# A change to a kernel

A Trainium2 kernel in Tile. Each change is traced through the code before it is run; then its result is given, and at the end why.

## The inputs

From the reference program:

~~~python
D_MODEL = 1024
BATCH = 1
SEQ = 512
DEPTH = 2
CTX_LEN = 256
GRID_W = 64
N_BRANCHES = 3
NA_HEADS = 8
NA_HEAD_DIM = 64
NA_WIDTH = NA_HEADS * NA_HEAD_DIM
NA_WIN_H = 8
NA_WIN_W = 16
GM_GROUPS = 4
GM_CHUNK = 128
GM_GROUP_DIM = 128
GM_WIDTH = GM_GROUPS * GM_GROUP_DIM
MLA_HEADS = 8
MLA_Q_RANK = 256
MLA_KV_RANK = 128
MLA_NOPE = 64
MLA_ROPE = 32
MLA_V = 64
MLA_QK = MLA_NOPE + MLA_ROPE
ROPE_AXIS_PAIRS = MLA_ROPE // 4
ROPE_THETA = 10000.0
FFN_HIDDEN = 4 * D_MODEL
Q_BLOCK = 128
NORM_EPS = 1e-6
NEG_INF = -1e30
MOD_SCALE = 0.5
OFF_NA_K = 0
OFF_NA_V = OFF_NA_K + NA_WIDTH
OFF_MLA_CKV = OFF_NA_V + NA_WIDTH
OFF_MLA_KR = OFF_MLA_CKV + MLA_KV_RANK
N_CTX_COLS = OFF_MLA_KR + MLA_ROPE
OFF_NA_Q = N_CTX_COLS
OFF_GM_U = OFF_NA_Q + NA_WIDTH
OFF_GM_V = OFF_GM_U + GM_WIDTH
OFF_MLA_CQ = OFF_GM_V + GM_WIDTH
OFF_GATES = OFF_MLA_CQ + MLA_Q_RANK
N_IN_COLS = OFF_GATES + N_BRANCHES * D_MODEL
DEPTH_2 = 1
MEM_LEN = 256
HEAD_DIM = 64
EPS = 1e-6
SB_HEADS = 8
MEM_HEADS = 4
def setup_inputs(seed=0):
    out = dict(first_inputs(seed))
    for name, value in second_inputs(seed + 1).items():
        if name != "x":
            out[name + "_2"] = value
    return out
def setup_inputs(seed=0):
    import zlib
    import numpy as np
    out = dict(_drawn_inputs(seed))
    spreads = {}
    factors = {'ctx': 3.119,
     'g_norm1': 7.886,
     'g_norm2': 4.118,
     'na_q_gain': 8.0,
     'na_k_gain': 8.0,
     'na_rpb': 8.0,
     'gm_ln_g': 8.0,
     'gm_ln_b': 8.0,
     'gm_b_s': 8.0,
     'mla_cq_gain': 8.0,
     'mla_ckv_gain': 8.0,
     'mla_q_gain': 8.0,
     'mla_k_gain': 8.0,
     'g_mix_2': 6.493,
     'g_mem_2': 8.0,
     'g_q_dil_2': 8.0,
     'g_k_dil_2': 8.0,
     'g_q_mem_2': 8.0,
     'g_k_mem_2': 8.0,
     'b_gate_2': 53.937,
     'g_ffn_2': 64.0}
    for name, (base, spread) in spreads.items():
        noise = np.random.default_rng([zlib.crc32(name.encode()), seed]).standard_normal(out[name].shape)
        drawn = base * np.exp(spread * noise) if base else spread * noise
        out[name] = jnp.asarray(drawn.astype(out[name].dtype))
    for name, factor in factors.items():
        out[name] = (out[name] * factor).astype(out[name].dtype)
    return out
~~~

## The kernel

This version passes the check below. Parts that the changes do not touch are left out, as marked.

~~~python
from contextlib import ExitStack
import numpy as np
import concourse.bass as bass
import concourse.tile as tile
from concourse import mybir
import concourse._compat as _compat
def _warn_once_fixed(msg, *args, **kwargs):
    pass
_compat.warn_once_per_call_stack = _warn_once_fixed
_compat.log.warn_once_per_call_stack = _warn_once_fixed
try:
    import concourse.bass as _b
# ... lines 13 to 15 left out
FT = mybir.dt.float32
FR = mybir.dt.float32r
I32 = mybir.dt.int32
U32 = mybir.dt.uint32
AF = mybir.ActivationFunctionType
OP = mybir.AluOpType
AX = mybir.AxisListType
PSUM = bass.MemoryType.PSUM
P = 128
T = 512
C = 256
# ... lines 27 to 43 left out
def pack_tm(w, kk):
    K, W = w.shape
# ... lines 46 to 54 left out
class Vecs:
    def __init__(self):
        self.parts, self.off, self.n = [], {}, 0
# ... lines 58 to 66 left out
        return np.ascontiguousarray(np.concatenate(self.parts, axis=1))
class Net:
    def __init__(self, tc, es, ap, voff):
        self.tc, self.nc, self.ap, self.voff = tc, tc.nc, ap, voff
        self.es = es
        self.cpool = es.enter_context(tc.tile_pool(name="cst", bufs=1))
        self.wpool = es.enter_context(tc.tile_pool(name="wts", bufs=2))
        self.spool = es.enter_context(tc.tile_pool(name="sml", bufs=2))
        self.pd = es.enter_context(tc.tile_pool(name="pd", bufs=2, space=PSUM))
        self.pb = es.enter_context(tc.tile_pool(name="pb", bufs=3, space=PSUM))
        self.pg = es.enter_context(tc.tile_pool(name="pg", bufs=1, space=PSUM))
        nc = self.nc
        v = ap["vec"]
        self.npool = es.enter_context(tc.tile_pool(name="nrm", bufs=1))
        self.flip = self.turn = 0
        self.vec = self.cpool.tile([P, v.shape[1]], FT, name="vec")
        nc.sync.dma_start(self.vec, v)
        self.ident = self.v("ident")
        self.ones = self.v("ones")
# ... lines 86 to 88 left out
    def bank(self):
        return self.pb.tile([P, 512], FT, name="b")
# ... lines 91 to 105 left out
    def split(self, src, hi, lo, pool=False):
# ... lines 107 to 109 left out
    def diff(self, lo, src, hi, pool=False):
        (self.nc.gpsimd if pool else self.nc.vector).tensor_tensor(lo, src, hi, op=OP.subtract)
    def rsqrt(self, dst, ss, n, scale, rows=P):
# ... lines 113 to 116 left out
        V = nc.vector
        V.tensor_scalar(a, ss, scale, EPS, op0=OP.mult, op1=OP.add)
        V.tensor_scalar(t.bitcast(I32), a.bitcast(I32), 1, None, op0=OP.arith_shift_right)
# ... lines 120 to 125 left out
class Stream:
    def __init__(self, net, src, ahead):
        self.n, self.src, self.total = net, src, src.shape[0]
        self.pos = self.done = 0
        self.ahead = ahead
        self.tiles = {}
        self.pool_lo = False
    def _emit(self):
        net, nc, u = self.n, self.n.nc, self.done
# ... lines 135 to 143 left out
        net.split(w, hi, lo, pool=self.pool_lo)
# ... lines 145 to 158 left out
def gemm_fm(net, ws, m_n, kt, srcs, evac, bank=None):
    nc = net.nc
    bank = bank or net.any
    g = 1024 // (kt * P)
    for m in range(m_n):
        if m % g == 0:
            hi, lo = ws.get()
            hi = hi.rearrange("p (g k c) -> p g k c", g=g, k=kt)
            lo = lo.rearrange("p (g k c) -> p g k c", g=g, k=kt)
        ps = []
        for xh, xl, n in srcs:
            ps.append(bank()[:, :n])
        for (xh, xl, n), o in zip(srcs, ps):
            for k in range(kt):
                mm3(nc, o, hi[:, m % g, k], lo[:, m % g, k], xh[:, k], xl[:, k], k == 0, k == kt - 1)
        evac(m, ps)
def gemm_tm(net, ws, kt, kk, W, stat, widths, evac):
    nc = net.nc
    ps = [b[:, :w] for b, w in zip(net.banks(len(widths)), widths)]
# ... lines 178 to 191 left out
class SumSq:
    def __init__(self, net, n, pool=None):
        self.net, self.pool, self.n = net, pool or net.npool, n
        self.bufs = 2 if pool else 1
        self.acc = net.npool.tile([P, n], FT, name="sqa%d" % n)
# ... lines 197 to 203 left out
        nc.vector.tensor_tensor(self.acc, self.acc, sq, op=OP.add)
def norm_stat(net, pool, src, n, sq=None):
# ... lines 206 to 220 left out
    nc.tensor.matmul(bc, net.ones, dg, start=True, stop=True)
    return bc
def norm_apply(net, pool, src, n, A, B, hi, lo, bc, ks=range(8)):
# ... lines 224 to 238 left out
def norm_fm(net, pool, src, n, A, B, hi, lo, sq=None):
    norm_apply(net, pool, src, n, A, B, hi, lo, norm_stat(net, pool, src, n, sq))
class Mod:
    def __init__(self, net, ap, tiles, dst):
        self.net, self.ap, self.tiles, self.dst = net, ap, tiles, dst
        self.pos = 0
        self.pool = None
# ... lines 246 to 248 left out
        net, nc = self.net, self.net.nc
# ... lines 250 to 256 left out
    def step(self, n):
        net, nc = self.net, self.net.nc
        if self.pool is None:
            return
        for _ in range(n):
            if self.pos >= len(self.tiles):
                return
            l, j, both = self.tiles[self.pos]
            if self.pos % 2 == 0:
                self.w = self.pool.tile([P, 2, D], FT, name="mw", bufs=2)
                u = self.ap["modw"]
                nc.sync.dma_start(self.w, bass.AP(tensor=u.tensor, offset=u.offset + (l * 48 + j) * P * D,
                                                  ap=[[D, P], [P * D, 2], [1, D]]))
            for i in range(2 if both else 1):
                junk = self.pool.tile([P, D], FT, name="mj")
                nc.vector.tensor_tensor_reduce(out=junk, in0=self.w[:, self.pos % 2], in1=self.sb[i], scale=1.0,
                                               scalar=0.0, op0=OP.mult, op1=OP.add,
                                               accum_out=self.dst[i][l][:, j:j + 1])
            self.pos += 1
    def derive(self, l, which, i, out_a, g):
        net, nc = self.net, self.net.nc
# ... lines 278 to 284 left out
class Pipe:
    def __init__(self, net, pool):
        self.net, self.pool = net, pool
    def softmax(self, src, W, bias, scale):
        net, nc = self.net, self.net.nc
# ... lines 290 to 292 left out
        if bias is not None:
            nc.vector.tensor_tensor_reduce(out=p, in0=src, in1=bias, scale=1.0, scalar=-3e38, op0=OP.add, op1=OP.max,
                                           accum_out=mx)
            src = p
# ... lines 297 to 299 left out
        nc.scalar.activation(p, src, AF.Exp, bias=mx, scale=scale, accum_out=sm)
        return p, sm
    def norm(self, p, sm, i):
        net, nc = self.net, self.net.nc
# ... lines 304 to 308 left out
    def trans(self, p, W):
        net, nc = self.net, self.net.nc
        nb = W // P
        pT = self.pool.tile([P, 6, P], FT, name="pT", bufs=4)
        for a in range(0, nb, 4):
# ... lines 314 to 317 left out
            dst = pT[:, a:e].rearrange("p a b -> p (a b)")
# ... lines 319 to 341 left out
class Block1:
    def __init__(self, net, ws, l, h, nq, y, mod):
        self.net, self.ws, self.l, self.h, self.nq, self.y, self.mod = net, ws, l, h, nq, y, mod
        self.N = nq * P
        self.tc = net.tc
# ... lines 347 to 355 left out
        net, nc = self.net, self.net.nc
# ... lines 357 to 374 left out
    def na(self):
        net, nc, tc, l, ws, nq = self.net, self.net.nc, self.tc, self.l, self.ws, self.nq
        with ExitStack() as es:
            p1 = es.enter_context(tc.tile_pool(name="na1", bufs=1))
# ... lines 379 to 384 left out
            with tc.tile_pool(name="na2", bufs=1) as p2:
                raws = {}
                def evac_n(nm, n):
# ... lines 388 to 391 left out
                    def f(t, o):
# ... lines 393 to 395 left out
                        nc.vector.tensor_reduce(ss[:, t * 8:t * 8 + 8], sq.rearrange("p (h d) -> p h d", d=64),
                                                axis=AX.X, op=OP.add)
# ... lines 398 to 414 left out
                for nm in ("kraw", "qraw"):
                    raw = raws[nm][0]
                    n = 6 if nm == "kraw" else nq
                    for pr in range(4):
                        for a, e in ((0, 4), (4, n)):
# ... lines 420 to 428 left out
                            else:
                                nc.vector.tensor_scalar(qP[:64, 2 * pr, a * P:e * P], b[:64, :w], gqk[:64], None,
                                                        op0=OP.mult)
                                nc.scalar.activation(qP[64:, 2 * pr + 1, a * P:e * P], b[64:, :w], AF.Copy,
                                                     scale=gqk[64:])
# ... lines 434 to 485 left out
    def mla(self):
        net, nc, tc, l, ws, nq = self.net, self.net.nc, self.tc, self.l, self.ws, self.nq
        sc = 96.0 ** -0.5
        with ExitStack() as es:
            p1 = es.enter_context(tc.tile_pool(name="ml1", bufs=1))
# ... lines 491 to 501 left out
            G = nc.gpsimd
# ... lines 503 to 527 left out
            with tc.tile_pool(name="ml2", bufs=1) as p2:
# ... lines 529 to 560 left out
            for hf in range(2):
                MARK(nc, "mla-proj")
                with ExitStack() as e2:
# ... lines 564 to 567 left out
                    with tc.tile_pool(name="ml4", bufs=1) as p4:
# ... lines 569 to 611 left out
                        for hd in range(4):
                            for raw, dst, n in ((kraw, kT, 6), (qraw, qT, nq)):
                                for a, e in ((0, 4), (4, n)):
# ... lines 615 to 622 left out
                                    else:
                                        nc.scalar.activation(dst[:96, hd, a * P:e * P], b[:96, :w], AF.Copy,
                                                             scale=gcol[:, a // 4:a // 4 + 1])
# ... lines 626 to 654 left out
    def gm(self):
        net, nc, tc, l, ws, nq = self.net, self.net.nc, self.tc, self.l, self.ws, self.nq
        with ExitStack() as es:
            p1 = es.enter_context(tc.tile_pool(name="gm1", bufs=1))
            vg = p1.tile([P, 4, self.N], FT, name="vg")
            ug = p1.tile([P, 4, self.N], FT, name="ug")
# ... lines 661 to 692 left out
            for g in range(4):
                for a, e in ((0, 4), (4, nq)):
# ... lines 695 to 706 left out
                    if a == 0:
                        for bb in range(4):
                            src = y.rearrange("p (r b c) -> p b r c", b=4, r=8, c=16)[:, bb]
# ... lines 710 to 712 left out
def ffn(net, ws, srcs, hb, x, gt, pl, after, mod, sqs):
    nc = net.nc
    nt = 32 // hb
    N = sum(s[2] for s in srcs)
    for bk in range(nt):
        hid = [pl.tile([P, hb, N], FR, name=nm, bufs=2) for nm in ("hdh", "hdl")]
        def ev1(m, ps):
# ... lines 720 to 727 left out
            mod.step(2)
        gemm_fm(net, ws, hb, 8, srcs, ev1)
        hs, a = [], 0
        for s in srcs:
            hs.append((hid[0][:, :, a:a + s[2]], hid[1][:, :, a:a + s[2]], s[2]))
            a += s[2]
        def ev2(m, ps):
            for i, o in enumerate(ps):
                xt = x[i][:, m]
                if after is not None and bk == nt - 1 and i == 0:
                    after(m, o, gt[i][:, m:m + 1], xt)
                else:
                    nc.vector.scalar_tensor_tensor(xt, o, gt[i][:, m:m + 1], xt, op0=OP.mult, op1=OP.add)
                    if bk == nt - 1:
                        sqs[i].add(m, xt)
        gemm_fm(net, ws, 8, hb, hs, ev2)
def merge2(net, ws, br, srcs, ysrc, kt, N, dst, out, bias, tick):
    nc, tc = net.nc, net.tc
    g = 1024 // (kt * P)
    with tc.tile_pool(name="mg%d" % br, bufs=1) as pl:
        sig = {}
        prev = {}
        def gate(m, ps):
            s = pl.tile([P, N], FT, name="sig", bufs=g + 2)
            for i, o in enumerate(ps):
# ... lines 753 to 758 left out
            if br:
                t = pl.tile([P, N], FT, name="mprev", bufs=g + 2)
                nc.sync.dma_start(t, dst[:, m, :N])
                prev[m] = t
            tick()
        def prod(m, ps):
            s = sig.pop(m)
            for i, o in enumerate(ps):
# ... lines 767 to 771 left out
            if br < 2:
                nc.sync.dma_start(dst[:, m, :N], s)
            else:
                net.split(s, out[0][:, m], out[1][:, m])
        for mp in range(8 // g):
            gemm_fm(net, ws, g, 8, srcs, lambda m, ps: gate(g * mp + m, ps))
            gemm_fm(net, ws, g, kt, ysrc, lambda m, ps: prod(g * mp + m, ps))
def gates(net, ws, srcs, bias, pl, gsig, fill, tick):
    nc = net.nc
    cnt = [0]
    N = sum(q[2] for q in srcs)
    def bank():
        cnt[0] += 1
        return net.own() if cnt[0] <= fill or cnt[0] % 2 else net.bank()
    def ev(m, ps):
        s = pl.tile([P, N], FT, name="sig", bufs=2)
        for i, o in enumerate(ps):
# ... lines 789 to 795 left out
    gemm_fm(net, ws, 8, 8, srcs, ev, bank)
def prods(net, ws, br, gsig, ysrc, kt, N, dst, out):
    nc, tc = net.nc, net.tc
    with tc.tile_pool(name="mg%d" % br, bufs=1) as pl:
        ld = {}
        def load(m):
            if m < 8:
                ld[m] = [pl.tile([P, N], FT, name="msig", bufs=4)]
                nc.sync.dma_start(ld[m][0], gsig[:, m, :N])
                if br:
                    ld[m].append(pl.tile([P, N], FT, name="mprev", bufs=4))
                    nc.sync.dma_start(ld[m][1], dst[:, m, :N])
        def prod(m, ps):
# ... lines 809 to 811 left out
            for i, o in enumerate(ps):
# ... lines 813 to 816 left out
            if br < 2:
                nc.sync.dma_start(dst[:, m, :N], s)
# ... lines 819 to 822 left out
        gemm_fm(net, ws, 8, kt, ysrc, prod)
class Block2:
    def __init__(self, net, ws, h, y):
        self.net, self.ws, self.h, self.y, self.tc = net, ws, h, y, net.tc
    def stick(self):
        net, nc, tc, ws, h = self.net, self.net.nc, self.tc, self.ws, self.h
        with ExitStack() as es:
            p1 = es.enter_context(tc.tile_pool(name="sb1", bufs=1))
# ... lines 831 to 835 left out
            def evq(m, ps):
                nc.scalar.activation(qT[:, m], ps[0], AF.Copy, scale=0.125)
            def evk(m, ps):
                nc.scalar.copy(kP[:64, 2 * m], ps[0][:64])
                nc.vector.tensor_copy(kP[64:, 2 * m + 1], ps[0][64:])
            gemm_fm(net, ws, 4, 8, srcs, evq)
            gemm_fm(net, ws, 4, 8, srcs, evk)
            def evv(t, o):
                nc.scalar.copy(vtm[:, t], o)
# ... lines 845 to 848 left out
            p2 = es.enter_context(tc.tile_pool(name="sb2", bufs=1))
# ... lines 850 to 852 left out
            acc = {}
# ... lines 854 to 856 left out
            tc.keep_in_program_order(nc.scalar.preload_act_table_set("natural_log_exp_and_others"))
            def s1(i):
# ... lines 859 to 869 left out
                nc.scalar.copy(ex, z)
                nc.scalar.activation(e, e, AF.Exp, scale=-1.0)
# ... lines 872 to 875 left out
            def s2(i):
# ... lines 877 to 880 left out
                for s in range(2):
                    c = net.bank()[:, :w]
                    nc.tensor.matmul(c, trin, sp[:, s], start=True, stop=False)
                    if kt < 3:
                        nc.tensor.matmul(c[:, P:], onesn, acc[pr][:, s, (kt + 1) * P:], start=False, stop=False)
                    nc.tensor.matmul(c[:, :P], net.ident, mneg, start=False, stop=True)
                    nc.vector.tensor_tensor(ex[:, s], ex[:, s], c, op=OP.add)
                if kt == 3:
                    acc[pr] = p2.tile([P, 2, 512], FT, name="sacc", bufs=2)
                    nc.gpsimd.tensor_copy(acc[pr][:, :, 384:], sp)
                elif kt:
                    a = acc[pr]
# ... lines 893 to 896 left out
            def s3(i):
                pr, kt = units[i]
                if kt == 3:
                    os[pr] = net.bank()
# ... lines 901 to 919 left out
    def dil(self):
        net, nc, tc, ws, h = self.net, self.net.nc, self.tc, self.ws, self.h
        with ExitStack() as es:
            p1 = es.enter_context(tc.tile_pool(name="dl1", bufs=1))
# ... lines 924 to 929 left out
            with tc.tile_pool(name="dl2", bufs=1) as p2:
# ... lines 931 to 934 left out
                for i in range(2):
                    raw = p2.tile([P, 4, 768], FT, name="draw%d" % i)
                    raws.append(raw)
                    for hf in range(2):
                        def ev(t, o, raw=raw, hf=hf, i=i):
# ... lines 940 to 942 left out
                            nc.vector.tensor_reduce(ss[:, i, t, hf * 6:hf * 6 + 6], sq.rearrange("p (h d) -> p h d", d=64),
                                                    axis=AX.X, op=OP.add)
# ... lines 945 to 949 left out
                for hf in range(2):
                    def evv(t, o, hf=hf):
                        nc.scalar.copy(vtm[:, t, hf * 384:hf * 384 + 384], o)
                    gemm_tm(net, ws, 8, 2, 384, stat, [384] * 4, evv)
                for i in range(2):
                    for pr in range(6):
                        b = net.bank()
                        for t in range(4):
                            nc.tensor.transpose(b[:, t * P:(t + 1) * P], raws[i][:, t, pr * P:(pr + 1) * P], net.ident)
                        if i == 1:
                            nc.scalar.copy(kT[:, pr], b)
                        else:
                            nc.vector.tensor_scalar(qP[:64, 2 * pr], b[:64], gqk[:64], None, op0=OP.mult)
                            nc.scalar.activation(qP[64:, 2 * pr + 1], b[64:], AF.Copy, scale=gqk[64:])
# ... lines 964 to 979 left out
            for jp in range(2):
                for r in range(4):
                    for s in range(2):
# ... lines 983 to 991 left out
                        def pv(a, c, jp=jp, r=r):
                            if r == 0:
                                os["x"] = net.bank()
                            o = os["x"]
                            vs = []
                            for blk, t in enumerate([0, 1, 2, 3, r, r]):
                                g = max(0, blk - 3)
                                vs.append([vtm[:, t, (4 * g + 2 * jp + s) * 64:(4 * g + 2 * jp + s + 1) * 64] for s in range(2)])
# ... lines 1000 to 1004 left out
                        units.append(dict(score=score, pv=pv))
                        i += 1
            pipe.run(units)
    def mem(self):
        net, nc, tc, ws, h = self.net, self.net.nc, self.tc, self.ws, self.h
        with ExitStack() as es:
            p1 = es.enter_context(tc.tile_pool(name="me1", bufs=1))
# ... lines 1012 to 1016 left out
            with tc.tile_pool(name="me2", bufs=1) as p2:
                mi = p2.tile([P, 8, C], FT, name="mi")
                nc.sync.dma_start(mi, net.ap["memT"])
                mh = [p2.tile([P, 8, C], FR, name=nm) for nm in ("mhh", "mhl")]
                with tc.tile_pool(name="me3", bufs=1) as p3:
# ... lines 1022 to 1026 left out
                def ev(raw, base):
                    def f(t, o):
                        nc.vector.tensor_copy(raw[:, t], o)
                        j = p2.tile([P, P], FT, name="ej", bufs=2)
                        for hd in range(4):
                            c = base + 4 * t + hd
                            nc.scalar.activation(j, o[:, hd * P:(hd + 1) * P], AF.Square, accum_out=ss[:, c:c + 1])
# ... lines 1034 to 1036 left out
                def evv(t, o):
                    nc.scalar.copy(vtm[:, t], o)
# ... lines 1039 to 1041 left out
                for raw, n, base, dst in ((kraw, 2, 16, kT), (qraw, 4, 0, qT)):
# ... lines 1043 to 1046 left out
                    for hd in range(4):
                        b = net.bank()
                        for t in range(n):
                            nc.tensor.transpose(b[:, t * P:(t + 1) * P], raw[:, t, hd * P:(hd + 1) * P], net.ident)
                        if raw is kraw:
                            nc.vector.tensor_copy(dst[:, hd], b[:, :n * P])
                        else:
                            nc.scalar.activation(dst[:, hd], b[:, :n * P], AF.Copy, scale=gqk)
# ... lines 1055 to 1059 left out
            for hd in range(4):
                for t in range(4):
# ... lines 1062 to 1066 left out
                    def pv(a, c, hd=hd, t=t):
                        if t == 1:
                            os["x"] = net.bank()
                        o = os["x"]
                        for i, pt in enumerate((a, c)):
# ... lines 1072 to 1076 left out
                            net.split(o, self.y[0][:, hd], self.y[1][:, hd])
                    units.append(dict(score=score, pv=pv))
            pipe.run(units)
STARTS = [16, 24, 29, 33, 36, 38, 40, 42, 43, 44, 45, 46, 47, 48, 49]
LENS = [16, 8, 5, 4, 3, 2, 2, 2]
TG = 32
# ... lines 1083 to 1088 stand in the diff
E_GB = (5, 4)
SP = 96
ND = T - SP
SG = SP // TG
def decode(net, p2, sv, ixf, t0, nt, outs, side=lambda: None):
    nc = net.nc
    V = nc.vector
    n = nt * 8
    r = slice(t0 * 8, t0 * 8 + n)
    s1, s2 = sv[:, 0, r], sv[:, 1, r]
    def tile(name, w=16, dt=FT, bufs=1):
        return p2.tile([P, 24, w], dt, name=name, bufs=bufs)[:, :n]
    cand = tile("cand", 50)
    off = 0
    for a, w in enumerate(LENS):
# ... lines 1104 to 1107 left out
    pos = tile("pos", dt=U32)
    for i in range(n):
        a = cand[:, i]
        V.max(out=top[:, i, :8], in_=a)
        V.max_index(out=pos[:, i, :8], in_max=top[:, i, :8], in_values=a)
        V.match_replace(out=a, in_to_replace=top[:, i, :8], in_values=a, imm_value=-3e38)
        V.max(out=top[:, i, 8:], in_=a)
        V.max_index(out=pos[:, i, 8:], in_max=top[:, i, 8:], in_values=a)
    gt = tile("gte")
    gs = tile("gsum", 1)
    V.tensor_tensor(gt, top, top[:, :, 0:1].to_broadcast([P, n, 16]), op=OP.subtract)
    nc.scalar.activation(gt, gt, AF.Exp)
    V.tensor_reduce(gs[:, :, 0], gt, axis=AX.X, op=OP.add)
    V.reciprocal(gs, gs)
    V.tensor_tensor(gt, gt, gs.to_broadcast([P, n, 16]), op=OP.mult)
    ps = tile("posf")
    V.tensor_copy(ps, pos)
# ... lines 1125 to 1130 left out
        V.tensor_tensor(b, b, tmp, op=OP.add)
    V.tensor_tensor(b, ps, b, op=OP.subtract)
    V.scalar_tensor_tensor(b, ps, 42.0, b, op0=OP.is_lt, op1=OP.mult)
    res = []
    for w, (key, lim) in enumerate(((ps, STARTS), (b, list(range(1, 16))))):
# ... lines 1136 to 1138 left out
        acc = tile("acc%d" % w)
        V.tensor_copy(acc, ix[:, :, 0:1].to_broadcast([P, n, 16]))
        for j in range(1, 16):
            tmp = tile("dtmp", bufs=3)
            V.scalar_tensor_tensor(tmp, key, float(lim[j - 1]), dx[:, :, j:j + 1].to_broadcast([P, n, 16]),
                                   op0=OP.is_ge, op1=OP.mult)
# ... lines 1145 to 1158 stand in the diff
        p1 = es.enter_context(tc.tile_pool(name="pr1", bufs=1))
# ... lines 1160 to 1194 stand in the diff
            sub = p2.tile([P, 16, P], FT, name="subk")
            nc.sync.dma_start(sub, net.ap["subT"])
            qs = {}
            def evq(m, ps):
                qs[m] = p2.tile([P, T], FT, name="pq", bufs=2)
                nc.scalar.copy(qs[m], ps[0])
                if m:
                    score(m - 1)
                early.step(1 if m % 2 else 0)
            def score(m):
                q = qs.pop(m)
                hd, pp = m // 2, m % 2
                b = net.bank()
# ... lines 1208 to 1210 left out
                nc.scalar.copy(sc.rearrange("p a b -> p (a b)"), b)
# ... lines 1212 to 1219 left out
            ws.pool_lo = True
            gemm_fm(net, ws, 16, 8, [(h[0], h[1], T)], evq)
            ws.pool_lo = False
            score(15)
            MARK(nc, "decode")
            ixf = p2.tile([P, 2, 32, 16], FT, name="ixf")
# ... lines 1226 to 1244 stand in the diff
                bk = net.bank()
                t0 = tg * TG + q * 4
                A = p3.tile([P, 4, P], FT, name="ohA", bufs=3)
                if q % 4 == 1:
                    for i in range(4):
                        G.tensor_scalar(A[:, i], iota, i1T[:, t0 + i:t0 + i + 1], None, op0=OP.is_equal)
                else:
                    V.tensor_tensor(A, iota[:, None, :].to_broadcast([P, 4, P]),
                                    i1T[:, t0:t0 + 4, None].to_broadcast([P, 4, P]), op=OP.is_equal)
                for i in range(4):
                    t = t0 + i
                    B = p3.tile([P, P], FT, name="ohB", bufs=6)
# ... lines 1257 to 1266 stand in the diff
        self.m = 0
    def step(self, n):
        net, nc, h = self.net, self.net.nc, self.h
        n = min(n, NS * NB - self.m)
        if n <= 0:
            return
        base = self.m
        def ev(m, ps):
            a = self.pl.tile([P, ND], FT, name="eact", bufs=2)
            nc.scalar.activation(a, ps[0], AF.Gelu)
            nc.sync.dma_start(self.adram[base + m], a)
        self.wp.pool_lo = True
# ... lines 1279 to 1314 stand in the diff
        pass
        net = Net(tc, es, ap, voff)
        dpool = es.enter_context(tc.tile_pool(name="dr", bufs=1, space=bass.MemoryType.DRAM))
        hpool = es.enter_context(tc.tile_pool(name="hp", bufs=1))
        hcs = ExitStack()
        hcp = hcs.enter_context(tc.tile_pool(name="hcp", bufs=1))
        cp = net.cpool
        modx = [[cp.tile([P, 48], FT, name="mod%d%d" % (i, l)) for l in range(L)] for i in range(2)]
        ab = cp.tile([P, 4, 8], FT, name="abx")
        mt = [(0, j, True) for j in range(48)] + [(1, j, j < 16) for j in range(48)]
        mod = Mod(net, ap, mt, modx)
        gsig = dpool.tile([P, 8, TC], FT, name="gsig")
# ... lines 1327 to 1333 stand in the diff
            if ctx:
                r.append([hcp.tile([P, 8, C], FR, name=nm) for nm in ("hch", "hcl")])
            return r
        def normx(l, w, xs, h, pl, sqs=(None, None), bcs=None):
            bcs = bcs or [norm_stat(net, pl, lambda k: s[:, k], n, q) for s, n, q in zip(xs, (T, C), sqs)]
            shs = []
            for i in range(len(xs)):
                shs.append(mod.derive(l, w, i, None, None))
# ... lines 1342 to 1349 left out
        with tc.tile_pool(name="pro", bufs=1) as pl:
# ... lines 1351 to 1357 left out
            b = net.bank()
# ... lines 1359 to 1366 left out
            for s, n in ((xi, T), (ci, C)):
# ... lines 1368 to 1370 left out
                sqs.append(q)
            bcs = [norm_stat(net, pl, None, n, q) for n, q in zip((T, C), sqs)]
# ... lines 1373 to 1376 left out
            b = net.bank()
            for j in range(4):
                nc.tensor.transpose(b[:, j * P:(j + 1) * P], row[:, j * P:(j + 1) * P], net.ident)
# ... lines 1380 to 1382 left out
            mod.pos = 16
# ... lines 1384 to 1386 left out
        for l in range(L):
            nq = 6 if l == 0 else 4
            N = nq * P
            srcs = [(a[0], a[1], n) for a, n in zip(h, (T, C))][:1 if l else 2]
            with ExitStack() as ls:
                yp = ls.enter_context(tc.tile_pool(name="yp", bufs=1))
                y = [yp.tile([P, 4, N], FR, name=nm) for nm in ("yh", "yl")]
                ysrc = [(y[0][:, :, :T], y[1][:, :, :T], T)]
                if l == 0:
                    ysrc.append((y[0][:, :, T:], y[1][:, :, T:], C))
# ... lines 1397 to 1401 left out
                tick = lambda: mod.step(1)
# ... lines 1403 to 1407 left out
                with ExitStack() as ms:
                    if l == 0:
                        mod.start(ms.enter_context(tc.tile_pool(name="modp", bufs=1)))
# ... lines 1411 to 1415 left out
                    if l == 0:
                        mod.step(48 - mod.pos)
# ... lines 1418 to 1423 left out
                mg = [mo.tile([P, 8, N], FR, name=nm) for nm in ("mgh", "mgl")]
# ... lines 1425 to 1437 left out
                def wo_ev(m, ps):
                    for i, o in enumerate(ps):
# ... lines 1440 to 1443 left out
                if l == 0:
                    msrc.append((mg[0][:, :, T:], mg[1][:, :, T:], C))
                MARK(nc, "wout")
                gemm_fm(net, ws, 8, 8, msrc, wo_ev)
# ... lines 1448 to 1451 left out
            with tc.tile_pool(name="n2p", bufs=1) as pl:
                normx(l, 3, xs, h2, pl, sqs)
            gts = [mod.derive(l, 5, i, None, None) for i in range(len(xs))]
            srcs = [(a[0], a[1], n) for a, n in zip(h2, (T, C))]
            after = None
            sqs = [SumSq(net, n) for n in (T, C)[:len(xs)]]
            if l == L - 1:
                xne = ExitStack()
                xnp = xne.enter_context(tc.tile_pool(name="xnp", bufs=1))
                xn = xnp.tile([P, 8, T], FT, name="xn")
                def after(m, o, g, xt):
# ... lines 1463 to 1465 left out
                    vn = xn[:, m].rearrange("p (r b c) -> p b r c", **pv)
                    for b in range(4):
                        nc.vector.scalar_tensor_tensor(vn[:, b], vo[:, b], g, vx[:, b], op0=OP.mult, op1=OP.add)
                    sqs[0].add(m, xn[:, m])
            with ExitStack() as fs:
                if l == 0:
                    mod.start(fs.enter_context(tc.tile_pool(name="modp", bufs=1)))
                pl = fs.enter_context(tc.tile_pool(name="ffp", bufs=1))
                MARK(nc, "ffn")
                ffn(net, ws, srcs, 4 if l == 0 else 8, xs, gts, pl, after, mod, sqs)
                if l == 0:
                    mod.step(96 - mod.pos)
                    mod.stop()
            if l == 0:
# ... lines 1480 to 1486 left out
                with tc.tile_pool(name="n1p", bufs=1) as pl:
# ... lines 1488 to 1491 left out
        if upto == 1:
            nc.sync.dma_start(out, xn)
# ... lines 1494 to 1497 left out
        with tc.tile_pool(name="n1p", bufs=1) as pl:
            norm_fm(net, pl, lambda k: xn[:, k], T, net.v("gmix"), None, h[0], h[1], sqs[0])
        nc.sync.dma_start(xdr, xn)
        xne.close()
        with ExitStack() as ls:
            yp = ls.enter_context(tc.tile_pool(name="yp", bufs=1))
            y = [yp.tile([P, 4, T], FR, name=nm) for nm in ("yh", "yl")]
# ... lines 1505 to 1524 left out
            mg = [mo.tile([P, 8, T], FR, name=nm) for nm in ("mgh", "mgl")]
            merge(2, ysrc, 4, mg)
            sq = SumSq(net, T)
            xn = es.enter_context(tc.tile_pool(name="xnp", bufs=1, side="right")).tile([P, 8, T], FT, name="xn")
            nc.sync.dma_start(xn, xdr)
            def wo_ev(m, ps):
                nc.vector.tensor_tensor(xn[:, m], ps[0], xn[:, m], op=OP.add)
                sq.add(m, xn[:, m])
            MARK(nc, "wout")
            gemm_fm(net, ws, 8, 8, [(mg[0], mg[1], T)], wo_ev)
        MARK(nc, "normf")
        h = newh(False)[0]
        with tc.tile_pool(name="n1p", bufs=1) as pl:
            norm_fm(net, pl, lambda k: xn[:, k], T, net.v("gffn"), None, h[0], h[1], sq)
# ... lines 1539 to 1549 stand in the diff
    vs = Vecs()
    def fm(a):
        return np.ascontiguousarray(a.T.reshape(8, P, -1).transpose(1, 0, 2))
    r, b, c = np.meshgrid(np.arange(8), np.arange(4), np.arange(16), indexing="ij")
    perm = np.zeros(T, np.int64)
    perm[(b * P + r * 16 + c).ravel()] = (r * 64 + b * 16 + c).ravel()
    ar["xT"] = fm(f["x"][0][perm])
    ar["ctxT"] = fm(f["ctx"][0])
    ar["c"] = f["c"].reshape(1, D)
    ar["cc"] = f["c_ctx"].reshape(1, D)
    vs.add("ccol", np.stack([cols_of(f["c"].reshape(-1)), cols_of(f["c_ctx"].reshape(-1))], 2))
    ar["modn"] = f["w_mod"][0][:, :2048].reshape(8, P, 2048)
    ar["modw"] = np.ascontiguousarray(f["w_mod"].transpose(0, 2, 1)).reshape(L * 48, P, D)
    vs.add("ident", np.eye(P))
# ... lines 1564 to 1586 left out
    ar["natab"] = natab
# ... lines 1588 to 1590 left out
    for l in range(L):
        W = f["w_in"][l]
        units += [pack_tm(W[:, 0:512], 2), pack_tm(W[:, 512:1024], 2), pack_tm(W[:, 1184:1696], 2)]
        G = W[:, 2976:]
        wo = [f["na_w_o"][l], f["gm_w_o"][l], f["mla_w_o"][l]]
        def mg(br):
            g = pack_fm(G[:, br * D:(br + 1) * D])
# ... lines 1598 to 1602 left out
        units.append(pack_tm(np.concatenate([W[:, 1024:1152], W[:, 1152:1184], W[:, 2720:2976]], 1), 2))
        mg(2)
        units.append(pack_fm(f["w_out"][l]))
        hb = 512 if l == 0 else 1024
        for i in range(4096 // hb):
            units.append(pack_fm(f["ffn_w1"][l][:, i * hb:(i + 1) * hb]))
            units.append(pack_fm(f["ffn_w2"][l][i * hb:(i + 1) * hb]))
# ... lines 1610 to 1623 left out
        wuq.append(f["mla_w_uq"][l].reshape(2, P, 768).transpose(1, 0, 2))
        wukv.append(f["mla_w_ukv"][l])
        gmws.append(f["gm_w_s"][l].transpose(2, 0, 1))
    W = f["w_in_2"][0]
    G = f["w_gate_2"][0]
    def mg2(br, wo):
        g, o = pack_fm(G[:, br * D:(br + 1) * D]), pack_fm(wo)
# ... lines 1631 to 1633 left out
    for i in range(6):
        units.append(pack_tm(W[:, 1536 + 384 * i:1920 + 384 * i], 2))
# ... lines 1636 to 1639 left out
    units.append(pack_fm(f["w_out_2"][0]))
    units.append(pack_fm(f["w_peer_q_2"][0]))
    ar["memT"] = fm(f["mem_2"][0])
    ar["subT"] = f["peer_subkeys_2"][0].transpose(3, 0, 1, 2).reshape(P, 16, P)
    U = f["peer_u_2"][0].reshape(P, P, 8, P).transpose(1, 3, 2, 0).reshape(P, P, 1024)
    V = f["peer_v_2"][0].reshape(P, 16, 8, 8, P).transpose(1, 3, 0, 2, 4).reshape(P, P, 1024)
    U, V = U.reshape(16, 8, P, 1024), V.reshape(16, 8, P, 1024)
    seq = [U[i] for i in range(NS)]
# ... lines 1648 to 1653 stand in the diff
    vs.add("gmem", cols_of(f["g_mem_2"][0]))
    vs.add("gffn", cols_of(f["g_ffn_2"][0]))
    vs.add("dlq", np.tile(f["g_q_dil_2"][0], 2)[:, None])
    vs.add("dlk", np.tile(f["g_k_dil_2"][0], 2)[:, None])
    vs.add("meq", f["g_q_mem_2"][0][:, None])
    vs.add("mek", f["g_k_mem_2"][0][:, None])
# ... lines 1660 to 1667 left out
    for j in range(4):
        for r0 in range(4):
            qt = 4 * np.arange(P) + r0
            for g, dl in enumerate((1, 4, 16)):
# ... lines 1672 to 1681 left out
    ar["diltab"] = dtab
    ar["mrope"], ar["gmrow"] = mrope, gmrow
    ar["wuq"] = np.stack(wuq)
    ar["wukv"] = np.stack(wukv)
    ar["gmws"] = np.stack(gmws)
    ar["ws"] = np.concatenate(units, 0)
    ar["vec"] = vs.array()
    ar = {k: np.ascontiguousarray(v) for k, v in ar.items()}
    return ar, vs.off, perm
def kernel(**inputs):
    import concourse.bacc as _bacc
    from concourse.bass_utils import run_bass_kernel_spmd as _run
    ar, voff, _ = prepare(inputs)
    nc = _bacc.Bacc("TRN2", target_bir_lowering=False, num_devices=1)
    arrays, ap = {}, {}
    for name, a in ar.items():
# ... lines 1698 to 1705 left out
~~~

## The check

Each version is built for the chip and then run in the instruction-level simulator with its race detector on. The run must end, and the outputs must be finite and agree with the reference within bounds. A version can fail by a data race, a semaphore race, a deadlock, NaN or inf, wrong values, a read of memory that it has not written, or a refusal by the build. The simulator fills memory that was never written with NaN and refuses most reads of bytes that still belong to an earlier tile. Tile gives a tile its slot at its first write; tiles of one tag take their slots in the order in which the code first writes them, while other ready work may be reordered; a deadlock over slots is found when the kernel is built.

## Change 1, to the kernel above

~~~diff
--- before.py
+++ after.py
@@ -1083,6 +1083,7 @@
 NTG = T // TG
 NB = 8
 NS = 16
+G_MX = (1, 2)
 G_DEC = (2,)
 E_DEC = (1, 2)
 G_GB = (6,)
@@ -1145,14 +1146,15 @@
             V.tensor_tensor(acc, acc, tmp, op=OP.add)
             side()
         res.append(acc)
-    for src, dst in ((res[0], outs[0]), (res[1], outs[1]), (gt, outs[2])):
+    res.append(gt)
+    for src, dst in zip(res, outs if t0 or SP < P else ()):
         bk = net.bank()
         s = src.rearrange("p (t h) k -> p t (h k)", t=nt)
         for t in range(nt):
             nc.tensor.transpose(bk[:, t * P:(t + 1) * P], s[:, t], net.ident)
         nc.scalar.copy(dst[:, t0 * P:(t0 + nt) * P], bk[:, :nt * P])
     return res
-def peer_route(net, ws, h, gdram, early):
+def peer_route(net, ws, h, gdram, early, sparse):
     nc, tc = net.nc, net.tc
     V, G = nc.vector, nc.gpsimd
     with ExitStack() as es:
@@ -1160,35 +1162,12 @@
         i1T = p1.tile([P, T], FT, name="i1T")
         i2T = p1.tile([P, T], FT, name="i2T")
         gtT = p1.tile([P, T], FT, name="gtT")
-        idx = p1.tile([P, P], I32, name="sidx")
-        act = p1.tile([P, P], FT, name="sact")
-        hs = p1.tile([P, 1024], FT, name="hs")
-        idr = p1.tile([P, P], FR, name="idr")
-        V.tensor_copy(idr, net.ident)
-        pos = [0]
         cnt = [0]
         def side(g, e):
             c = cnt[0]
             cnt[0] += 1
-            gather(g[c % len(g)])
+            sparse.step(g[c % len(g)])
             early.step(e[c % len(e)])
-        def gather(n):
-            while n and pos[0] < P:
-                j = pos[0]
-                ug = p1.tile([P, 1024], FT, name="ug", bufs=4)[:SP]
-                tc.keep_in_program_order(G.indirect_dma_start(
-                    out=ug, out_offset=None, in_=net.ap["u"],
-                    in_offset=bass.IndirectOffsetOnAxis(ap=idx[:SP, j:j + 1], axis=0)))
-                V.tensor_tensor_reduce(out=ug, in0=ug, in1=hs[:SP], scale=1.0, scalar=0.0, op0=OP.mult, op1=OP.add,
-                                       accum_out=act[:SP, j:j + 1])
-                pos[0] += 1
-                n -= 1
-        for a in range(2):
-            b = net.bank()
-            for k in range(4):
-                for i in range(2):
-                    nc.tensor.matmul(b[:, k * P:(k + 1) * P], h[i][:, a * 4 + k, :P], idr, start=i == 0, stop=i == 1)
-            nc.scalar.copy(hs[:, a * 512:a * 512 + 512], b)
         with tc.tile_pool(name="pr2", bufs=1) as p2:
             sv = p2.tile([P, 2, 32, 16], FT, name="sv")
             ix = p2.tile([P, 2, 32, 16], U32, name="ix")
@@ -1226,19 +1205,12 @@
             V.tensor_copy(ixf, ix)
             outs = (i1T, i2T, gtT)
             res = decode(net, p2, sv, ixf, 0, 1, outs)
-            V.scalar_tensor_tensor(idx, res[0].rearrange("p h k -> p (h k)"), 128.0, res[1].rearrange("p h k -> p (h k)"),
-                                   op0=OP.mult, op1=OP.add)
+            sparse.pairs(*[a.rearrange("p h k -> p (h k)") for a in res])
             decode(net, p2, sv, ixf, 1, 3, outs, lambda: side(G_DEC, E_DEC))
         p3 = es.enter_context(tc.tile_pool(name="pr3", bufs=1))
         MARK(nc, "gbuild")
         iota = net.v("iota")
-        for i, tg in enumerate(list(range(SG, NTG)) + list(range(SG))):
-            if i == NTG - SG:
-                gather(P)
-                nc.scalar.activation(act[:SP], act[:SP], AF.Gelu)
-                bk = net.bank()
-                nc.tensor.transpose(bk[:, :SP], act[:SP], net.ident[:SP, :SP])
-                V.tensor_tensor(gtT[:, :SP], gtT[:, :SP], bk[:, :SP], op=OP.mult)
+        for i, tg in enumerate(range(SG, NTG)):
             stg = p3.tile([P, P, TG], FT, name="gstg", bufs=2)
             sv_ = stg.rearrange("p j t -> p t j")
             for q in range(TG // 4):
@@ -1257,10 +1229,62 @@
                     V.tensor_scalar(B, iota, i2T[:, t:t + 1], gtT[:, t:t + 1], op0=OP.is_equal, op1=OP.mult)
                     nc.tensor.matmul(bk[:, i * P:(i + 1) * P], A[:, i], B, start=True, stop=True)
                 nc.scalar.copy(sv_[:, q * 4:q * 4 + 4], bk.rearrange("p (t j) -> p t j", t=4))
-            nc.sync.dma_start(gdram[tg], stg.rearrange("p j t -> p (j t)"))
+            nc.sync.dma_start(gdram[i], stg.rearrange("p j t -> p (j t)"))
             if i == 0:
                 cnt[0] = 0
             side(G_GB, E_GB)
+class Sparse:
+    def __init__(self, net, h, pl):
+        self.net, self.pl, self.pos = net, pl, 0
+        nc = net.nc
+        self.idx = pl.tile([P, P], I32, name="sidx")
+        self.gt = pl.tile([P, P], FT, name="sgt")
+        self.w = pl.tile([P, P], FT, name="sact")
+        self.hs = pl.tile([P, 1024], FT, name="hs")
+        self.acc = pl.tile([P, 1024], FT, name="sacc")
+        idr = pl.tile([P, P], FR, name="idr")
+        nc.vector.tensor_copy(idr, net.ident)
+        for a in range(2):
+            b = net.bank()
+            for k in range(4):
+                for i in range(2):
+                    nc.tensor.matmul(b[:, k * P:(k + 1) * P], h[i][:, a * 4 + k, :P], idr, start=i == 0, stop=i == 1)
+            nc.scalar.copy(self.hs[:, a * 512:a * 512 + 512], b)
+    def pairs(self, i1, i2, gt):
+        V = self.net.nc.vector
+        V.scalar_tensor_tensor(self.idx, i1, 128.0, i2, op0=OP.mult, op1=OP.add)
+        V.tensor_copy(self.gt, gt)
+    def step(self, n):
+        net, V = self.net, self.net.nc.vector
+        while n and self.pos < 2 * P:
+            j, second = self.pos % P, self.pos >= P
+            g = self.pl.tile([P, 1024], FT, name="ug", bufs=4)[:SP]
+            net.tc.keep_in_program_order(net.nc.gpsimd.indirect_dma_start(
+                out=g, out_offset=None, in_=net.ap["v" if second else "u"],
+                in_offset=bass.IndirectOffsetOnAxis(ap=self.idx[:SP, j:j + 1], axis=0)))
+            w, acc = self.w[:SP, j:j + 1], self.acc[:SP]
+            if not second:
+                V.tensor_tensor_reduce(out=g, in0=g, in1=self.hs[:SP], scale=1.0, scalar=0.0, op0=OP.mult, op1=OP.add,
+                                       accum_out=w)
+                if j == P - 1:
+                    net.nc.scalar.activation(self.w[:SP], self.w[:SP], AF.Gelu)
+                    V.tensor_tensor(self.w[:SP], self.w[:SP], self.gt[:SP], op=OP.mult)
+            elif j == 0:
+                V.tensor_scalar(acc, g, w, None, op0=OP.mult)
+            else:
+                V.scalar_tensor_tensor(acc, g, w, acc, op0=OP.mult, op1=OP.add)
+            self.pos += 1
+            n -= 1
+    def finish(self, x):
+        net, nc = self.net, self.net.nc
+        self.step(2 * P)
+        for a in range(2):
+            b = net.bank()
+            for k in range(4):
+                c = (a * 4 + k) * P
+                nc.tensor.transpose(b[:, k * SP:(k + 1) * SP], self.acc[:SP, c:c + P], net.ident[:SP, :SP])
+            o = x[:, a * 4:a * 4 + 4, :SP]
+            nc.vector.tensor_tensor(o, o, b[:, :4 * SP].rearrange("p (k t) -> p k t", t=SP), op=OP.add)
 class Early:
     def __init__(self, net, wp, h, adram, pl):
         self.net, self.wp, self.h, self.adram, self.pl = net, wp, h, adram, pl
@@ -1279,36 +1303,39 @@
         gemm_fm(net, self.wp, n, 8, [(h[0][:, :, SP:], h[1][:, :, SP:], ND)], ev, net.dbl)
         self.wp.pool_lo = False
         self.m += n
-def peer_mix(net, ws, h, x, gdram, adram, out):
+def peer_mix(net, ws, h, x, gdram, adram, sparse, out):
     nc, tc = net.nc, net.tc
+    n = 0
     with tc.tile_pool(name="pm", bufs=1) as pl:
         for bk in range(P // NB):
-            gt = pl.tile([P, NTG, NB, TG], FT, name="gt")
+            gt = pl.tile([P, NTG - SG, NB, TG], FT, name="gt")
             nc.sync.dma_start(gt.rearrange("p a j t -> p a (j t)"),
                               gdram.rearrange("a p f -> p a f")[:, :, bk * NB * TG:(bk + 1) * NB * TG])
-            wh = pl.tile([P, NB, T], FR, name="wgh", bufs=2)
-            wl = pl.tile([P, NB, T], FR, name="wgl", bufs=2)
+            wh = pl.tile([P, NB, ND], FR, name="wgh", bufs=2)
+            wl = pl.tile([P, NB, ND], FR, name="wgl", bufs=2)
             def mix(m, a):
                 av = a.rearrange("p (a t) -> p a t", t=TG)
-                nc.vector.tensor_tensor(av[:, SG:], av[:, SG:], gt[:, SG:, m], op=OP.mult)
-                nc.vector.tensor_copy(av[:, :SG], gt[:, :SG, m])
+                nc.vector.tensor_tensor(av, av, gt[:, :, m], op=OP.mult)
                 net.split(a, wh[:, m], wl[:, m], pool=True)
             def ev1(m, ps):
-                a = pl.tile([P, T], FT, name="act", bufs=2)
-                nc.scalar.activation(a[:, SP:], ps[0], AF.Gelu)
+                a = pl.tile([P, ND], FT, name="act", bufs=2)
+                nc.scalar.activation(a, ps[0], AF.Gelu)
                 mix(m, a)
             if bk < NS:
                 for m in range(NB):
-                    a = pl.tile([P, T], FT, name="act", bufs=2)
-                    nc.sync.dma_start(a[:, SP:], adram[bk * NB + m])
+                    a = pl.tile([P, ND], FT, name="act", bufs=2)
+                    nc.sync.dma_start(a, adram[bk * NB + m])
                     mix(m, a)
             else:
                 gemm_fm(net, ws, NB, 8, [(h[0][:, :, SP:], h[1][:, :, SP:], ND)], ev1)
             def ev2(m, ps):
-                nc.vector.tensor_tensor(x[:, m], x[:, m], ps[0], op=OP.add)
+                nc.vector.tensor_tensor(x[:, m, SP:], x[:, m, SP:], ps[0], op=OP.add)
+                sparse.step(G_MX[(bk * NB + m) % len(G_MX)])
                 if bk == P // NB - 1:
                     nc.scalar.dma_start(out[:, m], x[:, m])
-            gemm_fm(net, ws, 8, NB, [(wh, wl, T)], ev2)
+            if bk == P // NB - 1:
+                sparse.finish(x)
+            gemm_fm(net, ws, 8, NB, [(wh, wl, ND)], ev2)
 def program(tc, ap, voff, out, upto=99):
     nc = tc.nc
     with ExitStack() as es:
@@ -1327,7 +1354,7 @@
         xdr = dpool.tile([P, 8, T], FT, name="xdr")
         dram = dpool.tile([P, 8, TC], FT, name="mscr")
         adram = dpool.tile([NS * NB, P, ND], FT, name="ascr")
-        gdram = dpool.tile([NTG, P, P * TG], FT, name="gscr")
+        gdram = dpool.tile([NTG - SG, P, P * TG], FT, name="gscr")
         ws = Stream(net, ap["ws"], 2)
         def newh(ctx):
             r = [[hpool.tile([P, 8, T], FR, name=nm) for nm in ("hh", "hl")]]
@@ -1539,11 +1566,12 @@
         MARK(nc, "route")
         wp = Stream(net, ap["wp"], 2)
         early = Early(net, wp, h, adram, es.enter_context(tc.tile_pool(name="pe", bufs=1, side="right")))
-        peer_route(net, ws, h, gdram, early)
+        sparse = Sparse(net, h, early.pl)
+        peer_route(net, ws, h, gdram, early, sparse)
         MARK(nc, "early")
         early.step(P)
         MARK(nc, "pmix")
-        peer_mix(net, wp, h, xn, gdram, adram, out)
+        peer_mix(net, wp, h, xn, gdram, adram, sparse, out)
 def prepare(inp):
     f = {k: np.asarray(v) for k, v in inp.items()}
     ar = {}
@@ -1648,6 +1676,7 @@
     for i in range(16):
         seq += ([U[i]] if i >= NS else []) + [V[i]]
     ar["u"] = f["peer_u_2"][0]
+    ar["v"] = f["peer_v_2"][0]
     ar["wp"] = np.concatenate(seq, 0)
     vs.add("bgate", cols_of(f["b_gate_2"][0]))
     vs.add("gmix", cols_of(f["g_mix_2"][0]))
~~~

### Trace

1. Hunks in order.
- `G_MX = (1, 2)`: new constant, gather steps per `ev2` call.
- `decode`: `gt` joins `res`; the transposes into `outs` run only if `t0 or SP < P`.
- `peer_route`: new argument `sparse`; `idx`, `act`, `hs`, `idr`, `ug`, `gather` leave pool `pr1`; `side` calls `sparse.step`.
- `sparse.pairs` replaces the `idx` computation.
- The gbuild loop covers `range(SG, NTG)` only; the Gelu/transpose block on `gtT[:, :SP]` goes; the store goes to `gdram[i]`.
- Class `Sparse`: tiles `sidx`, `sgt`, `sact` [128,128], `hs`, `sacc` [128,1024], `idr`, `ug` (bufs 4) in pool `pe`; banks from `pb` (bufs 3, tag `b`).
- `peer_mix`: `gt` has 13 groups; `wgh`, `wgl`, `act` have width ND; `ev2` updates `x[:, m, SP:]` and calls `sparse.step`; `finish` precedes the last GEMM.
- `gdram` shrinks to NTG − SG rows; `Sparse` is built before `peer_route`; input `v` is added.

2. Constants: T = 512, TG = 32, NTG = 16, SP = 96, SG = 3, ND = 416 = 13 × 32. `P // NB` = 16 = NS, so `bk < NS` always holds and `ev1` never runs.

3. `decode`. Does the first call lose its transposes? With t0 = 0, `outs if t0 or SP < P else ()` gives `outs`, since 96 < 128. The zip pairs res[0]→`i1T`, res[1]→`i2T`, `gt`→`gtT`, as before. Columns 96..127, which gbuild reads at tg = 3, are written by this call.

4. `pairs`. The three arguments are [128, 8, 16] views, flattened to [128, 128]. `self.idx` = i1 × 128 + i2 into I32, at most 127 × 128 + 127 = 16383, exact in fp32. Does the `gte` tile (bufs 1) block the second `decode`? Its last readers from the first call are the transposes and `V.tensor_copy(self.gt, gt)`, which need nothing from the second call. The slot is released and the second call's `gte` takes it. `sgt` holds gate[token, pair] on all 128 partitions.

5. Name `sacc`. `stick` uses the same name in pool `sb2`, a different pool that closed earlier. `ug` in `gm` sits in pool `gm1`. No tag is shared with `eact` in `pe`.

6. `step`, run by hand. pos 0: j = 0, gather `u[idx[:96, 0]]` into `g` [96, 1024], reduce against `hs[:96]` into `w[:96, 0]`. pos 127: column 127, then Gelu over `self.w[:SP]` and the product with `self.gt[:SP]`; all 128 columns are written by then. pos 128: `second`, j = 0, `acc = g * w[:, 0]`, the first write of `acc[:96]`, with no read of it. pos 129..255: `acc = g * w + acc`. Every operand starts at partition 0, so both SBUF inputs share a quadrant. Partitions 96..127 of `w`, `acc`, `g` are never read. The first `step` comes from `side` in the second `decode`, after `pairs` wrote `idx` and `gt`. The indirect DMA stays on GpSimd; `v` is FT, as is `g`, so no cast.

7. Step count. `peer_mix` alone asks for 128 calls alternating 1, 2 = 192 steps; gbuild asks 13 × 6 = 78; decode 2 per `side`. The loop stops at `self.pos < 2 * P`, and `finish` runs `self.step(2 * P)` for any remainder. The total is 256 whichever way it divides, and steps after `finish` in the last `ev2` calls do nothing.

8. Can `ug` with 4 slots and `keep_in_program_order` lock up? Gather k+4 waits for the vector consumer of gather k. That consumer needs only `hs`, `w`, `acc` and the gather itself; for the second half it needs the Gelu on ScalarE, which needs the 128 reduces issued before it. All these dependences point backward in program order, so the ring has no cycle.

9. `hs`. For a = 0, 1 and k = 0..3, hi and lo accumulate into columns k × 128 with `start` on i = 0. The Trainium skill, "PSUM — Partial Sum Buffer", states that a first matmul clears bits, not data, over the bank. Group k is finished before group k+1 starts, so each start clears only completed sums, and the copy reads all 512 columns. `h` is written by `norm_fm` before `Sparse(...)` is built.

10. `gdram`. Writes: i = 0..12 for tg = 3..15, 13 rows of a 13-row tile. The read at bk takes columns bk × 256..+256 of 4096; bk = 15 ends at 4096. `gt[:, :, m]` is [128, 13, 32]; `av` is [128, 416/32 = 13, 32]. Group a is tg = a + 3, tokens 96 + 32a, which matches column 32a of `adram`, built from `h[:, :, SP:]`. Every row read has been written.

11. Dense GEMM. `hs` of width 416 fits one bank; `wh`, `wl` [128, 8, 416] are fully written by eight `split` calls; `ps[0]` [128, 416] is added to `x[:, m, SP:]`. The stream `wp` is consumed as before: one unit per m, 128 in this phase.

12. Value of the sparse part. Before, tokens 0..95 received Σ over experts of (gate × Gelu(u·h)) × v through the one-hot matrix. Now `acc[t] = Σ_j w[t, j] × v[idx[t, j]]`. Is the row index the same for `v` as for `u`? `V` is reshaped as (P, 16, 8, ...), so expert = i1 × 128 + (bk × 8 + k) = i1 × 128 + i2, the value in `idx`. Experts chosen twice for a token add in both forms. The sum is fp32 throughout.

13. `finish`. Each transpose takes `acc[:96, c:c+128]` with `ident[:96, :96]` and writes [128, 96] fp32 at columns k × 96; k = 3 ends at 384 ≤ 512. The earlier fp32 transposes are read as data only, so cleared bits do no harm. The read `b[:, :384]` covers exactly the written columns. Partition p of block a × 4 + k is feature (4a + k) × 128 + p, the layout of `x`. The add has one PSUM input. The first bank goes free after its add; `pb` has 3 slots and no GEMM bank is held open across it.

14. Does the output store see the sparse sum? `sparse.finish(x)` is traced before the last `gemm_fm`, whose `ev2` issues `dma_start(out[:, m], x[:, m])`. The store reads `x[:, m]` after both writes in program order, a read-after-write that Tile tracks. `x[:, :, :SP]` receives its update once.

15. Space. `pe` grows by 4 × 512 B + 2 × 4096 B + 4 × 4096 B = 26624 B. During routing `pr1` loses 22016 − 512 = 21504 B, a net gain of 5120 B. During `peer_mix`, `pm` shrinks: `gt` 3072, `wgh`/`wgl` 12288, `act` 768 = 16128 B, a net gain of 10496 B. The tiles of `Stream`, `rsqrt` and part of `pr2` lie in omitted lines, so the total cannot be formed.

16. Forecast. No fault follows from the printed lines. The riskiest new access is the read of `acc` and the store of `x[:, m]`; they are closed by `self.step(2 * P)` in `finish` and by `sparse.finish(x)` standing before the last GEMM. The residual risk is a build refusal for space from the extra 5 KiB during routing. The version is expected to pass.

Verdict before the run: it passes the check (chance of passing: 80 in 100).

### Result

The version produced NaN or inf.

~~~text
NonfiniteError: gscr_95 has 393216 nan elements, 92.3076923076923%
~~~

## Trying a fix

The message counts 393216 NaN elements, 92.3077 percent of 425984 = 13 × 128 × 256: the size of one `peer_mix` load of `gt` from `gdram`, with 12 of its 13 rows never written. The change stores to `gdram[i]`, where `i` is meant to number the token groups. Between the loop header and that store, `for i in range(4)` rebinds `i`, so it is 3 at every store. All 13 groups go to row 3, and step 10 of the trace took them for rows 0 to 12. The repair must supply a group row that the inner loops leave alone: `tg - SG` runs from 0 to 12. The neighbouring `if i == 0` reads the same overwritten name and never resets `cnt`; it becomes `tg == SG`, and the enumeration goes.

~~~diff
--- before.py
+++ after.py
@@ -1211,5 +1211,5 @@
         MARK(nc, "gbuild")
         iota = net.v("iota")
-        for i, tg in enumerate(range(SG, NTG)):
+        for tg in range(SG, NTG):
             stg = p3.tile([P, P, TG], FT, name="gstg", bufs=2)
             sv_ = stg.rearrange("p j t -> p t j")
@@ -1230,6 +1230,6 @@
                     nc.tensor.matmul(bk[:, i * P:(i + 1) * P], A[:, i], B, start=True, stop=True)
                 nc.scalar.copy(sv_[:, q * 4:q * 4 + 4], bk.rearrange("p (t j) -> p t j", t=4))
-            nc.sync.dma_start(gdram[i], stg.rearrange("p j t -> p (j t)"))
-            if i == 0:
+            nc.sync.dma_start(gdram[tg - SG], stg.rearrange("p j t -> p (j t)"))
+            if tg == SG:
                 cnt[0] = 0
             side(G_GB, E_GB)
~~~

Groups 3 to 15 now fill rows 0 to 12 once each, so every load of `gt` reads written memory and group a holds tokens 96 + 32a. No tile changes size, and the build already accepted the space. Resetting `cnt` can only shift the split of `early` steps, whose remainder `early.step(P)` takes. What remains is a fault in the gathers from `v` or in `finish`, which the NaN stop may have hidden; their indices and ordering read as sound. Chance of passing: 90 in 100.

The patched version passed the check.

The run confirms that the loads of `gt` now read written rows and that outputs agree with the reference; the patched version was not run on a chip. The patch cures the fault and gives up nothing: gathers, overlap and the 13-row `gdram` stay. Renaming `i` in the inner loop that follows the `if`/`else` and in the one inside `if q % 4 == 1:` should serve as well and keep `gdram[i]`; that was not run. The `if tg == SG:` hunk was not tested alone, so its need is not proven; it can affect at most pacing.

## Why change 1 failed

A Python `for` target is an ordinary name of the function: an inner loop over it leaves its last value behind, and the outer header sets it again only at the next trip. The rule comes from the language and the printed code.

Before the change the store used `gdram[tg]`, a name that nothing in the body rebinds, so the same rebinding did no harm there. A chip would be harmed too (not run): twelve gate groups would be read from unwritten DRAM.

The trace in hindsight. Step 10 went wrong: "Writes: i = 0..12 for tg = 3..15, 13 rows of a 13-row tile" and "Every row read has been written." Its "Group a is tg = a + 3" falls with them, since only row 3 was ever stored. It took the value from the `enumerate` header. Step 1 noted "the store goes to `gdram[i]`", yet no step followed the name through the body when the index changed from `tg` to `i`.

Step 11 calls the moving operand `hs`, which is the name inside `ffn`; here it is `(wh, wl, ND)`. Step 15's "22016 − 512 = 21504" is wrong: `pr1` loses all 22016 B, and the 26624 B that `pe` gains already count `idr` among the four 512 B tiles. The net gain during routing is 4608 B (`sacc` and `sgt`), not 5120 B; the 10496 B for `peer_mix` is right. Step 16's "extra 5 KiB" repeats that slip, and its "No fault follows from the printed lines" rests on the false step 10. The space risk of step 16 did not occur: the failing version and the patched version both built.

To carry over. When a change switches an index to an outer loop variable, search the loop body between the header and the use for an inner `for`, or any other assignment, that rebinds the same name, and take the value that the name holds at the use.
